# A change to a kernel

A Trainium2 kernel in raw Bass. Each change is traced through the code before it is run; then its result is given, and at the end why.

## The inputs

From the reference program:

~~~python
D_MODEL = 1024
BATCH = 1
SEQ = 128
DEPTH = 1
DEC_BATCH = 1
DEC_SEQ = 1024
PAST_LEN = 128
GRID_W = 64
D_MIX = D_MODEL
N_HEADS_A = 4
HEAD_DIM_A = 64
V_DIM_A = 2 * HEAD_DIM_A
D_ATTN = N_HEADS_A * V_DIM_A
D_RG = D_MIX - D_ATTN
RG_BLOCKS = 8
RG_BLOCK_W = D_RG // RG_BLOCKS
RG_C = 8.0
CONV_W = 4
CONV_PAD_LEFT = 2
D_FF = 2816
N_MOD = 9
D_IN = 3 * D_ATTN + 2 * D_RG
ROPE_BASE = 10000.0
QBLOCK = 128
EPS = 1e-6
kernel_name = 'hymba_diffattn_rglru_macaron_dit_step'
_drawn_inputs = setup_inputs
def setup_inputs(seed: int = 0) -> dict:
    key = jax.random.key(seed)
    ks = jax.random.split(key, 32)
    f32 = jnp.float32
    nrm = lambda kk, shape, s: jax.random.normal(kk, shape, f32) * s
    a0 = jax.random.uniform(ks[24], (DEPTH, 2, D_RG), f32, 0.9, 0.999)
    return {
        'x_prompt': nrm(ks[0], (BATCH, SEQ, D_MODEL), 1.0),
        'x_sample': nrm(ks[1], (DEC_BATCH, DEC_SEQ, D_MODEL), 1.0),
        'cache_attn_k': nrm(ks[2], (DEC_BATCH, DEPTH, PAST_LEN, N_HEADS_A, 2 * HEAD_DIM_A), 1.0),
        'cache_attn_v': nrm(ks[3], (DEC_BATCH, DEPTH, PAST_LEN, N_HEADS_A, V_DIM_A), 1.0),
        'state_rglru': nrm(ks[4], (DEC_BATCH, DEPTH, 2, D_RG), 0.5),
        'c': nrm(ks[5], (DEC_BATCH, D_MODEL), 1.0),
        'c_ctx': nrm(ks[6], (D_MODEL,), 1.0),
        'norm_g': 1.0 + nrm(ks[7], (DEPTH, 3, D_MODEL), 0.01),
        'w_mod': nrm(ks[8], (DEPTH, D_MODEL, N_MOD * D_MODEL), D_MODEL ** -0.5),
        'b_mod': nrm(ks[9], (DEPTH, N_MOD * D_MODEL), 0.01),
        'ffn_w_gate': nrm(ks[10], (DEPTH, 2, D_MODEL, D_FF), D_MODEL ** -0.5),
        'ffn_w_up': nrm(ks[11], (DEPTH, 2, D_MODEL, D_FF), D_MODEL ** -0.5),
        'ffn_w_down': nrm(ks[12], (DEPTH, 2, D_FF, D_MODEL), D_FF ** -0.5),
        'w_in': nrm(ks[13], (DEPTH, D_MODEL, D_IN), D_MODEL ** -0.5),
        'w_out': nrm(ks[14], (DEPTH, D_MIX, D_MODEL), D_MIX ** -0.5),
        'diff_lambda': nrm(ks[15], (DEPTH, 4, HEAD_DIM_A), 0.1),
        'subln_g': 1.0 + nrm(ks[16], (DEPTH, V_DIM_A), 0.01),
        'conv_w': nrm(ks[17], (DEPTH, CONV_W, D_RG), CONV_W ** -0.5),
        'conv_b': nrm(ks[18], (DEPTH, D_RG), 0.01),
        'rg_w_r': nrm(ks[19], (DEPTH, 2, RG_BLOCKS, RG_BLOCK_W, RG_BLOCK_W), RG_BLOCK_W ** -0.5),
        'rg_b_r': nrm(ks[20], (DEPTH, 2, D_RG), 0.01),
        'rg_w_i': nrm(ks[21], (DEPTH, 2, RG_BLOCKS, RG_BLOCK_W, RG_BLOCK_W), RG_BLOCK_W ** -0.5),
        'rg_b_i': nrm(ks[22], (DEPTH, 2, D_RG), 0.01),
        'rg_lambda': jnp.log(a0) - jnp.log1p(-a0),
        'final_g': 1.0 + nrm(ks[23], (D_MODEL,), 0.01),
    }
def setup_inputs(seed=0):
    import zlib
    import numpy as np
    out = dict(_drawn_inputs(seed))
    spreads = {}
    factors = {'cache_attn_k': 36.832,
     'cache_attn_v': 32.208,
     'state_rglru': 13.732,
     'norm_g': 5.923,
     'b_mod': 2.69,
     'subln_g': 200.0,
     'conv_b': 13.313,
     'rg_b_r': 48.387,
     'rg_b_i': 35.796,
     'final_g': 197.181}
    for name, (base, spread) in spreads.items():
        noise = np.random.default_rng([zlib.crc32(name.encode()), seed]).standard_normal(out[name].shape)
        drawn = base * np.exp(spread * noise) if base else spread * noise
        out[name] = __import__('jax').numpy.asarray(drawn.astype(out[name].dtype))
    for name, factor in factors.items():
        out[name] = (out[name] * factor).astype(out[name].dtype)
    return out
~~~

## The kernel

This version passes the check below. Parts that the changes do not touch are left out, as marked.

~~~python
import math
from contextlib import ExitStack
import numpy as np
import concourse.bass as bass
from concourse import mybir
F32 = mybir.dt.float32
F32R = mybir.dt.float32r
ACT = mybir.ActivationFunctionType
ALU = mybir.AluOpType
AX = mybir.AxisListType
P = 128
D = 1024
KT = D // P
CTX = 128
LAT = 1024
T = CTX + LAT
CH = 384
NC = T // CH
FF = 2816
FT = FF // P
NG = FT // 2
NH = 4
DH = 64
RGT = 4
NB_MOD = 18
# ... lines 26 to 31 stand in the diff
def chunk(c):
    return slice(c * CH, (c + 1) * CH)
def conds(c):
    if c == 0:
        return [(0, 0, CTX), (1, CTX, CH)]
    return [(1, c * CH, (c + 1) * CH)]
def build(nc, a, out):
    ctx = ExitStack()
    with ctx:
        def sem(name):
            return ctx.enter_context(nc.semaphore(name))
        def sb(name, shape, dt=F32, stack=ctx):
            return stack.enter_context(nc.sbuf_tensor("sb_" + name, shape, dt))
        ones = sb("ones", [P, P])
        mod = sb("mod", [P, 9 * KT, 2])
# ... lines 47 to 49 left out
        eps = sb("eps", [P, 1])
# ... lines 51 to 55 left out
        subg = sb("subg", [P, 1])
# ... lines 57 to 60 left out
        tmp = sb("tmp", [P, 4, CH])
        rstd = sb("rstd", [P, CH])
        acts = ExitStack()
        hH = sb("hH", [P, KT, T], F32R, acts)
        hL = sb("hL", [P, KT, T], F32R, acts)
        with ExitStack() as s:
            stage = sb("stage", [P, 2, 4, 1024], F32, s)
        with ExitStack() as s:
# ... lines 69 to 72 left out
            hidH = sb("hidH", [P, 2, T], F32R, s)
            hidL = sb("hidL", [P, 2, T], F32R, s)
            modp = sb("modp", [P, 512], F32, s)
            cs = sb("cs", [P, KT, 32], F32, s)
            cin = sb("cin", [P, KT, 2], F32, s)
            sel = sb("sel", [P, 2], F32, s)
# ... lines 79 to 101 stand in the diff
        acts.close()
        with ExitStack() as s:
            qH = sb("qH", [P, T], F32R, s)
            qL = sb("qL", [P, T], F32R, s)
            kH = sb("kH", [P, KEYS], F32R, s)
            kL = sb("kL", [P, KEYS], F32R, s)
            vHL = sb("vHL", [P, KEYS // P, 2, P], F32R, s)
# ... lines 109 to 115 stand in the diff
        cons = sem("cons")
        xin = [sem(f"xin{k}") for k in range(KT)]
        staged = [sem(f"staged{i}") for i in range(2)]
        raw_full = [sem(f"raw_full{s}") for s in range(SLOTS)]
# ... lines 120 to 146 left out
        m_ready = sem("m_ready")
        m_ev = sem("m_ev")
# ... lines 149 to 155 left out
        rg_m = sem("rg_m")
        rg_s = sem("rg_s")
        rg_y = sem("rg_y")
        acst = sem("acst")
# ... lines 160 to 167 stand in the diff
        mx_ready = sem("mx_ready")
        e_done = sem("e_done")
        pd_ready = sem("pd_ready")
        t_ready = sem("t_ready")
        t_hi = sem("t_hi")
        t_lo = sem("t_lo")
        o_ready = sem("o_ready")
        o_half = sem("o_half")
        o_done = sem("o_done")
        o_ss = sem("o_ss")
# ... lines 178 to 184 stand in the diff
        w_ready = sem("w_ready")
        w_x = sem("w_x")
        y_done = sem("y_done")
# ... lines 188 to 194 stand in the diff
        N_SMALL = 16 * len(SMALLS)
        N_ACST = 16 * 6
        FIRST = {"g0": 3, "u0": 4}
        F1 = {"m0": (0, 0), "m1": (1, 0), "m2": (2, 0), "m3": (3, 0), "g1": (4, 0),
              "u1": (0, 1), "d0": (1, 1), "d1": (2, 1), "g0": (3, 1), "u0": (4, 1)}
        F2 = {"g1": (0, 0), "u1": (1, 0), "d0": (2, 0), "d1": (0, 1), "g0": (1, 1), "u0": (2, 1)}
        used_f1 = [0, 0, 0, 1, 1]
        used_in = [2 * NG, 2 * NG, 2 * NG, 2 * NG, 2 * NG]
        used_wo = [used_in[0] + 8, used_in[1] + 8, used_in[2] + 2, used_in[3] + 2, used_in[4]]
        used_f2 = [used_wo[0] + 4, used_wo[1] + 4, used_wo[2]]
# ... lines 205 to 214 left out
        def alone(eng):
            eng.sem_inc(passed[eng is nc.vector], 1)
        @blk.sync
        def _(sp):
            def load_raw(slot, n, src):
                sp.wait_ge(raw_used[slot], n + 1)
                sp.dma_start(raw[:, slot], src).then_inc(raw_full[slot], 16)
# ... lines 222 to 232 left out
            for dst, name in SMALLS:
                sp.dma_start(dst, a[name]).then_inc(smalls, 16)
            for k in range(KT):
                sp.dma_start(x[:, k], a["x"][k]).then_inc(xin[k], 16)
            for b in range(PRE):
                if b >= 2:
                    sp.wait_ge(mod_prod, b - 1)
                sp.dma_start(stage[:, b % 2], a["w_mod"][b].rearrange("q p n -> p q n")).then_inc(staged[b % 2], 16)
# ... lines 241 to 245 left out
            load_raw(0, used_in[0], a["w_in"][0])
            load_raw(1, used_in[1], a["w_in"][1])
            sp.wait_ge(ffn[0]["x"], 3 + NG * NC * KT)
            for k in range(KT):
                sp.dma_start(xd[k], x[:, k]).then_inc(spilled, 16)
            sp.wait_ge(nrm[1]["h"], NC * KT)
            sp.dma_start(gw, a["gw"]).then_inc(gw_in, 16)
            for e in range(2, 8):
                load_raw(e % 2, used_in[e % 2] + e // 2, a["w_in"][e])
            for n in range(4):
                load_raw(2 + n % 2, used_in[2 + n % 2] + n // 2, a["w_v"][n])
            with sp.Fori(0, 4) as i:
                for f in range(2):
# ... lines 259 to 278 stand in the diff
                for f in range(2):
                    load_raw(f, i + (used_wo[f] + 1), a["w_out"][i * 2 + (2 + f)])
            load_raw(*first(1, "g0"), a["w_gate"][FT])
            load_raw(*first(1, "u0"), a["w_up"][FT])
            with sp.Fori(0, NG - 1) as i:
                ffn_loads(1, i, False)
            ffn_loads(1, NG - 1, True)
            for c in range(NC):
                for k in range(KT):
                    sp.wait_ge(y_done, c * KT + k + 1)
                    sp.dma_start(out["y"][k, :, chunk(c)], x[:, k, chunk(c)]).then_inc(y_out, 16)
            sp.wait_ge(y_out, 16 * NC * KT)
        @blk.tensor
        def _(pe):
            for z in range(2):
                pe.sem_inc(ffn[z]["u"], 6)
                pe.sem_inc(ffn[z]["d"], 24)
            def three(o, wH, wL, xH, xL, begin, end):
                pe.matmul(o, wH, xH, start=begin, stop=False)
                pe.matmul(o, wH, xL, start=False, stop=False)
                return pe.matmul(o, wL, xH, start=False, stop=end)
# ... lines 300 to 380 left out
            def in_tile(i, f, slot_n):
                pe.wait_ge(raw_used[f], slot_n + 2)
                for c in range(NC):
                    pe.wait_ge(nrm[1]["h"], (c + 1) * KT)
                    pe.wait_ge(m_ev, i * 6 + (f * NC + c + 1))
# ... lines 386 to 388 left out
                    m.then_inc(m_ready, 1)
            def gates(j):
                pe.wait_ge(xc_ready, j + 1)
                for n in range(12):
# ... lines 393 to 396 left out
                    for r in (slice(0, DH), slice(DH, P)):
                        m = pe.matmul(ps[r, 6 + n % 2, 0:CH], gw[r, w], x[r, 0, chunk(c)], start=True, stop=True,
                                      tile_position=(r.start, r.start))
# ... lines 400 to 407 left out
            pe.wait_ge(m_ev, 6 + 24)
            for hf in range(2):
                for kk in range(2):
                    pe.wait_ge(raw_used[2 + kk], used_in[2 + kk] + hf + 2)
                for t in range(T // P):
# ... lines 413 to 415 left out
                    tk = slice(t * P, (t + 1) * P)
                    for k in range(KT):
                        wv = slice((k % 4) * 256, (k % 4 + 1) * 256)
                        m = three(ps[:, n % 6, 0:256], hH[:, k, tk], hL[:, k, tk], wiH[:, k // 4, wv], wiL[:, k // 4, wv],
                                  k == 0, k == KT - 1)
                    m.then_inc(v_ready, 1)
            pe.wait_ge(v_ev, 18)
# ... lines 423 to 486 stand in the diff
            with pe.Fori(0, NG - 1) as i:
                ffn_pe(1, i)
            ffn_pe(1, NG - 1)
            pe.wait_ge(ffn[1]["x"], 3 + NG * 24)
            for c in range(NC):
                stats(3, c)
        @blk.scalar
        def _(act):
# ... lines 495 to 501 stand in the diff
                    act.wait_ge(*free)
                act.activation(dst, raw[:, slot], ACT.Copy).then_inc(w_hi, 1)
            def squares(z, c):
                s = nrm[z]
                for k in range(KT):
# ... lines 507 to 511 left out
                    act.activation(tmp[:, k % 2], x[:, k, chunk(c)], ACT.Square).then_inc(s["sq"], 1)
            def root(z, c):
# ... lines 514 to 517 left out
                act.activation(rstd[:], ps[:, 6, 0:CH], ACT.Sqrt, bias=eps[:, 0:1]).then_inc(s["sd"], 1)
            def h_hi(z, c):
                s = nrm[z]
                for k in range(KT):
                    act.wait_ge(s["hf"], c * KT + k + 1)
                    act.activation(hH[:, k, chunk(c)], tmp[:, 2 + k % 2], ACT.Copy).then_inc(s["hi"], 1)
# ... lines 524 to 533 left out
            def mod_evac(b, used):
                act.wait_ge(mod_prod, b + 1)
                if used:
                    act.sem_inc(raw_used[3], 1)
                act.activation(modp[:], ps[:, 7, :], ACT.Copy).then_inc(mod_copy, 1)
# ... lines 539 to 600 left out
            for e in range(4, 8):
                j = e - 4
                for c in range(NC):
                    act.wait_ge(m_ready, e * NC + c + 1)
                    act.activation(xg[:, j, chunk(c)], ps[:, (e % 2) * NC + c, 0:CH], ACT.Gelu_apprx_tanh).then_inc(m_ev, 1)
# ... lines 606 to 611 left out
                for n in range(12):
                    c, g = n % NC, n // NC
                    act.wait_ge(gate_ready, j * 12 + n + 1)
                    act.activation(x[:, 1 + g, chunk(c)], ps[:, 6 + n % 2, 0:CH], ACT.Sigmoid,
                                   bias=gbias[:, j, g // 2, g % 2:g % 2 + 1]).then_inc(gate_ev, 1)
                act.wait_ge(gate_ev, j * 12 + 12)
                for d in range(2):
                    act.activation(x[:, 5 + d], x[:, 1 + 2 * d], ACT.Exp, scale=glam[:, 0, 2 * j + d:2 * j + d + 1]).then_inc(rg_a, 1)
                act.wait_ge(rg_a, 2 * j + 2)
                for d in range(2):
                    act.activation(x[:, 1 + 2 * d], x[:, 1 + 2 * d], ACT.Tanh,
                                   scale=glam[:, 1, 2 * j + d:2 * j + d + 1]).then_inc(rg_e, 1)
                for d in range(2):
                    act.wait_ge(rg_m, 2 * j + d + 1)
                    act.activation(x[:, 1 + 2 * d], x[:, 1 + 2 * d], ACT.Sqrt).then_inc(rg_s, 1)
# ... lines 627 to 632 left out
            act.wait_ge(rg_y, RGT)
            def qk_pair(i, last):
                for f in range(2):
                    for c in range(NC):
                        act.wait_ge(m_ready, i * 6 + (24 + f * NC + c + 1))
                        alone(act)
                        act.activation(x[:, i * 2 + f, chunk(c)], ps[:, f * NC + c, 0:CH], ACT.Copy).then_inc(m_ev, 1)
                    if not last:
                        cast(wiH[:, f], f, i + (used_in[f] + 5))
            with act.Fori(0, 3) as i:
                qk_pair(i, False)
# ... lines 644 to 707 stand in the diff
            act.wait_ge(w_x, 6 + 24)
            norm(2)
            with act.Fori(0, NG - 1) as i:
                ffn_act(1, i, False)
# ... lines 712 to 715 left out
        def _(dve):
            chain = [0]
            def link(ins):
                chain[0] += 1
                ins.then_inc(step, 1)
                dve.wait_ge(step, chain[0])
            def lo(dst, slot, n, hi, count):
                dve.wait_ge(w_hi, count)
                dve.tensor_tensor(dst, raw[:, slot], hi.bitcast(F32), ALU.subtract).then_inc(raw_used[slot], 1)
            def flat(w):
                return w.rearrange("p k n -> p (k n)")
            for s in range(SLOTS):
                dve.sem_inc(raw_used[s], 1)
            for z in range(2):
                dve.sem_inc(ffn[z]["prod"], 2)
                dve.sem_inc(ffn[z]["x"], 3)
# ... lines 732 to 738 stand in the diff
            dve.memset(cs[:], 0.0).then_inc(cons, 1)
            dve.wait_ge(smalls, N_SMALL)
            g0, g1 = glam[:, 0], glam[:, 1]
            lt = hout[:].rearrange("p a b -> p (a b)")
            link(dve.tensor_scalar(lt, g0, -1.0, 0.0, ALU.mult, ALU.max))
            link(dve.tensor_scalar(g1, g0, -1.0, None, ALU.mult))
            link(dve.tensor_tensor(g1, g0, g1, ALU.min))
# ... lines 746 to 761 left out
            def mod_add(b):
                dve.wait_ge(mod_sum, b + 1)
                at = slice(4 * b, 4 * b + 4) if isinstance(b, int) else bass.ds(b * 4, 4)
                dve.tensor_tensor(mod[:, at], ps[:, 7, 0:8].rearrange("p (n c) -> p n c", c=2), bmod[:, at],
                                  ALU.add).then_inc(mod_done, 1)
# ... lines 767 to 811 left out
            def ffn_dve(z, i, last, w0):
# ... lines 813 to 827 left out
                def add(c):
# ... lines 829 to 856 left out
            whi_in = 2 + 6 * NG - 2
# ... lines 858 to 870 left out
            for j in range(RGT):
# ... lines 872 to 879 left out
                dve.sem_inc(xc_ready, 1)
# ... lines 881 to 887 left out
                for d in range(2):
                    dve.wait_ge(rg_e, 2 * j + d + 1)
                    link(dve.tensor_tensor(x[:, 7], x[:, 5 + d], x[:, 5 + d], ALU.mult))
                    dve.scalar_tensor_tensor(x[:, 1 + 2 * d], x[:, 7], 1.0, x[:, 1 + 2 * d], ALU.add,
                                             ALU.mult).then_inc(rg_m, 1)
# ... lines 893 to 903 left out
                link(dve.tensor_tensor(x[:, 1], x[:, 1], x[:, 3], ALU.add))
                dve.wait_ge(m_ev, 6 + 3 * (e + 1))
                dve.tensor_tensor(xr[:, j], x[:, 1], xg[:, j], ALU.mult).then_inc(rg_y, 1)
            for hf in range(2):
                for t in range(9):
                    n = hf * 9 + t
                    dve.wait_ge(v_ready, n + 1)
                    dve.tensor_copy(v[:, t, hf * 256:(hf + 1) * 256], ps[:, n % 6, 0:256]).then_inc(v_ev, 1)
                for kk in range(2):
                    if hf == 0:
# ... lines 914 to 1026 stand in the diff
                lo(flat(guL[:, 0, j]), slot, n, flat(guH[:, 0, j]), whi_f2 + j + 1)
            dve.wait_ge(w_x, 6 + 24)
            for c in range(NC):
                apply(2, c)
            with dve.Fori(0, NG - 1) as i:
# ... lines 1032 to 1034 left out
            for c in range(NC):
                dve.wait_ge(nrm[3]["sd"], c + 1)
                link(dve.reciprocal(rstd[:], rstd[:]))
                for k in range(KT):
                    xt = x[:, k, chunk(c)]
                    dve.scalar_tensor_tensor(xt, xt, fg[:, k:k + 1], rstd[:], ALU.mult, ALU.mult).then_inc(y_done, 1)
                dve.wait_ge(y_done, (c + 1) * KT)
                dve.sem_inc(nrm[3]["h"], KT)
# ... lines 1043 to 1057 left out
def kernel(x_prompt, x_sample, cache_attn_k, cache_attn_v, state_rglru, c, c_ctx, norm_g, w_mod, b_mod,
# ... lines 1059 to 1065 left out
    cos, sin = rope_tables()
# ... lines 1067 to 1112 left out
~~~

## The check

Each version is built for the chip and then run in the instruction-level simulator with its race detector on. The run must end, and the outputs must be finite and agree with the reference within bounds. A version can fail by a data race, a semaphore race, a deadlock, NaN or inf, wrong values, a read of memory that it has not written, or a refusal by the build. The simulator fills memory that was never written with NaN and refuses most reads of bytes that still belong to an earlier tile.

## Change 1, to the kernel above

~~~diff
--- before.py
+++ after.py
@@ -26,6 +26,10 @@
 PRE = NB_MOD - NG
 SLOTS = 5
 EPS = 1e-6
+KEY_TILES = [1] + [9] * 8
+GROUP0 = [0] + [1 + 3 * t for t in range(9)]
+GROUPS = GROUP0[9]
+MIX_ORDER = (4, 5, 6, 7, 0, 1, 2, 3)
 LAM_INIT = 0.8 - 0.6 * math.exp(0.0)
 KEYS = T + 128
 GRID_W = 64
@@ -79,23 +83,24 @@
         mid = ExitStack()
         v = sb("v", [P, T // P, 512], F32, mid)
         xr = sb("xr", [P, RGT, T], F32, mid)
-        xg = sb("xg", [P, RGT, T], F32, mid)
         with ExitStack() as s:
+            xg = sb("xg", [P, RGT, T], F32, s)
             wiH = sb("wiH", [P, 2, 1024], F32R, s)
             wiL = sb("wiL", [P, 2, 1024], F32R, s)
         with ExitStack() as s:
             cosT = sb("cosT", [P, LAT], F32, s)
             sinT = sb("sinT", [P, LAT], F32, s)
+            swp = sb("swp", [P, LAT], F32, s)
             vc = sb("vc", [P, 512], F32, s)
             kc = sb("kc", [P, NH, P], F32, s)
             ident = sb("ident", [P, P], F32, s)
+            dl = sb("dl", [P, 4, DH], F32, s)
             mx = sb("mx", [P, 2, 2], F32, s)
             nmx = sb("nmx", [P, 2, 2], F32, s)
-            sums = sb("sums", [P, 2, 2], F32, s)
-            rec = sb("rec", [P, 2, 2], F32, s)
-            coef = sb("coef", [P, 2], F32, s)
-            ss = sb("ss", [P, 16], F32, s)
-            dl = sb("dl", [P, 4, DH], F32, s)
+            sums = sb("sums", [P, 3, 2], F32, s)
+            rec = sb("rec", [P, 3, 2], F32, s)
+            coef = sb("coef", [P, 3], F32, s)
+            ss = sb("ss", [P, NH, 9], F32, s)
             lams = sb("lams", [P, 4], F32, s)
             nlam = sb("nlam", [P, 1], F32, s)
         mid.close()
@@ -109,7 +114,6 @@
             pr = sb("pr", [P, 2, 2, T], F32, s)
             pTH = sb("pTH", [P, 2, 9, P], F32R, s)
             pTL = sb("pTL", [P, 2, 9, P], F32R, s)
-            rot = sb("rot", [P, T], F32, s)
         xd = nc.dram_tensor("x_spilled", [KT, P, T], F32, kind="Internal").ap()
         ps = ctx.enter_context(nc.psum_tensor("ps", [P, 8, 512], F32))
         smalls = sem("smalls")
@@ -160,8 +164,7 @@
         outs = sem("outs")
         lam_p = sem("lam_p")
         lam_e = sem("lam_e")
-        pp_c = sem("pp_c")
-        pp_f = sem("pp_f")
+        roped = sem("roped")
         pp_hi = sem("pp_hi")
         pp_lo = sem("pp_lo")
         s_ready = sem("s_ready")
@@ -178,7 +181,6 @@
         o_sd = sem("o_sd")
         o_nrm = sem("o_nrm")
         ot_ready = sem("ot_ready")
-        ot_done = sem("ot_done")
         mix_hi = sem("mix_hi")
         mix_lo = sem("mix_lo")
         xback = sem("xback")
@@ -188,7 +190,6 @@
         passed = [sem(f'passed{e}') for e in range(2)]
         y_out = sem("y_out")
         gw = tmp[:].rearrange("p a b -> p (a b)")[:, 0:1024]
-        o9 = tmp[:].rearrange("p a b -> p (a b)")[:, 0:T]
         SMALLS = ((cin[:], "c"), (bmod[:], "bmod"), (ng[:], "ng"), (fg[:], "fg"), (convw[:], "convw"),
                   (convb[:], "convb"), (gbias[:], "gbias"), (glam[:, 0], "glam"), (h0[:], "h0"),
                   (subg[:], "subg"), (sel[:], "sel"))
@@ -259,20 +260,19 @@
                     load_raw(f, i + (used_in[f] + 4), a["w_in"][i * 2 + (8 + f)])
             sp.wait_ge(rg_y, RGT)
             sp.dma_start(out["h"], hout[:]).then_inc(outs, 16)
+            for dst, name in ((cosT, "cos"), (sinT, "sin"), (vc, "vc"), (ident, "ident")):
+                sp.dma_start(dst[:], a[name]).then_inc(acst, 16)
+            sp.dma_start(kc[:], a["kc"].rearrange("h p t -> p h t")).then_inc(acst, 16)
+            sp.dma_start(dl[:].rearrange("p a b -> p (a b)"), a["dl"].partition_broadcast(P)).then_inc(acst, 16)
             sp.wait_ge(v_ev, 18)
             sp.dma_start(out["v"], v[:, 0]).then_inc(outs, 16)
             sp.wait_ge(m_ev, 6 + 16 * NC)
             sp.dma_start(out["k"].rearrange("h p t -> p h t"), x[:, 4:8, 0:CTX]).then_inc(outs, 16)
-            sp.wait_ge(m_ready, 16 * NC)
-            for dst, name in ((cosT, "cos"), (sinT, "sin"), (vc, "vc"), (ident, "ident")):
-                sp.dma_start(dst[:], a[name]).then_inc(acst, 16)
-            sp.dma_start(kc[:], a["kc"].rearrange("h p t -> p h t")).then_inc(acst, 16)
-            sp.dma_start(dl[:].rearrange("p a b -> p (a b)"), a["dl"].partition_broadcast(P)).then_inc(acst, 16)
             load_raw(0, used_wo[0], a["w_out"][0])
             load_raw(1, used_wo[1], a["w_out"][1])
             sp.wait_ge(outs, 48)
             sp.wait_ge(spilled, 16 * KT)
-            sp.wait_ge(mix_lo, NC * KT)
+            sp.wait_ge(pp_lo, NH * 5)
             for k in range(KT):
                 sp.dma_start(x[:, k], xd[k]).then_inc(xback, 16)
             with sp.Fori(0, 3) as i:
@@ -423,64 +423,79 @@
             with pe.Fori(0, 4) as i:
                 for f in range(2):
                     in_tile(i + 4, f, i + (used_in[f] + 4))
-            def scores(q, k0, k1):
-                parts = [(c, min(CH, k1 - k0 - c * CH)) for c in range(-(-(k1 - k0) // CH))]
-                for c, w in parts:
+            def scores(q, m):
+                k0, k1 = (0, CTX) if q == 0 else (CTX, KEYS)
+                r = slice(m * DH, (m + 1) * DH)
+                for c in range(-(-(k1 - k0) // CH)):
+                    w = min(CH, k1 - k0 - c * CH)
                     kk = slice(k0 + c * CH, k0 + c * CH + w)
                     for j, (A, B) in enumerate(((qH, kH), (qH, kL), (qL, kH))):
-                        for m in range(2):
-                            r = slice(m * DH, (m + 1) * DH)
-                            mm = pe.matmul(ps[:, 3 * m + c, 0:w], A[r, q * P:(q + 1) * P], B[r, kk],
-                                           start=j == 0, stop=j == 2, tile_position=(m * DH, 0))
-                            if j == 2 and (c, w) == parts[-1]:
-                                mm.then_inc(s_ready, 1)
+                        mm = pe.matmul(ps[:, 3 * m + c, 0:w], A[r, q * P:(q + 1) * P], B[r, kk],
+                                       start=j == 0, stop=j == 2, tile_position=(m * DH, 0))
+                mm.then_inc(s_ready, 1)
+            def group(hd, t, g):
+                nk = KEY_TILES[t]
+                if 3 * g >= nk:
+                    return
+                if g == 0:
+                    pe.wait_ge(pd_ready, hd * 9 + (t + 1))
+                pe.wait_ge(t_lo, hd * GROUPS + (GROUP0[t] + g + 1))
+                for k in range(3 * g, min(3 * g + 3, nk)):
+                    m = pe.transpose(ps[:, 6, (k % 3) * P:(k % 3 + 1) * P], pr[:, t % 2, 0, k * P:(k + 1) * P],
+                                     ident[:])
+                m.then_inc(t_ready, 1)
+            def values(hd, t):
+                nk = KEY_TILES[t]
+                pe.wait_ge(t_lo, hd * GROUPS + (GROUP0[t + 1] + 1))
+                pe.wait_ge(o_done, hd * 9 + (t + 2))
+                for k in range(nk):
+                    rhs = vHL[:, 0 if t == 0 else 1 + k].rearrange("p a b -> p (a b)")
+                    pe.matmul(ps[:, 7, 0:256], pTH[:, t % 2, k], rhs, start=k == 0, stop=False)
+                    m = pe.matmul(ps[:, 7, 0:256], pTL[:, t % 2, k], rhs, start=False, stop=k == nk - 1)
+                m.then_inc(o_ready, 1)
             pe.wait_ge(m_ev, 6 + 48)
             pe.wait_ge(acst, N_ACST)
             with pe.Fori(0, NH) as hd:
-                pe.wait_ge(pp_lo, hd * 7 + 7)
-                for n in range(10):
-                    if n < 9:
-                        if n > 0:
-                            pe.wait_ge(e_done, hd * 18 + 2 * n)
-                        scores(n, *((0, CTX) if n == 0 else (CTX, KEYS)))
-                    if n == 0:
-                        continue
-                    t = n - 1
-                    nk = 1 if t == 0 else 9
-                    groups = 1 if t == 0 else 3
-                    g0 = 0 if t == 0 else 1 + 3 * (t - 1)
-                    pe.wait_ge(pd_ready, hd * 9 + (t + 1))
-                    if t == 0:
-                        pe.wait_ge(ot_done, hd * 3 + 1)
-                    for g in range(groups):
-                        pe.wait_ge(t_lo, hd * 25 + (g0 + g + 1))
-                        for k in range(3 * g, min(3 * g + 3, nk)):
-                            m = pe.transpose(ps[:, 6, (k % 3) * P:(k % 3 + 1) * P], pr[:, t % 2, 0, k * P:(k + 1) * P],
-                                             ident[:])
-                        m.then_inc(t_ready, 1)
-                    pe.wait_ge(t_lo, hd * 25 + (g0 + groups + 1))
-                    pe.wait_ge(o_done, hd * 9 + (t + 2))
-                    for k in range(nk):
-                        rhs = vHL[:, 0 if t == 0 else 1 + k].rearrange("p a b -> p (a b)")
-                        pe.matmul(ps[:, 7, 0:256], pTH[:, t % 2, k], rhs, start=k == 0, stop=False)
-                        m = pe.matmul(ps[:, 7, 0:256], pTL[:, t % 2, k], rhs, start=False, stop=k == nk - 1)
-                    m.then_inc(o_ready, 1)
-                pe.wait_ge(o_nrm, hd + 1)
-                for g in range(3):
-                    pe.wait_ge(ot_done, hd * 3 + (g + 1))
-                    for k in range(3):
-                        m = pe.transpose(ps[:, 6, k * P:(k + 1) * P], tmp[:, g, k * P:(k + 1) * P], ident[:])
-                    m.then_inc(ot_ready, 1)
-            pe.wait_ge(mix_lo, NC * KT)
-            with pe.Fori(0, 4) as i:
+                pe.wait_ge(pp_lo, hd * 5 + 3)
+                for n in range(11):
+                    for m in range(2):
+                        if n < 9:
+                            if n > 0:
+                                pe.wait_ge(e_done, hd * 18 + (2 * n + m - 1))
+                            scores(n, m)
+                        if 0 < n < 10:
+                            group(hd, n - 1, m)
+                    if n == 2:
+                        pe.wait_ge(pp_lo, hd * 5 + 5)
+                    if n > 1:
+                        values(hd, n - 2)
+                    if 0 < n < 10:
+                        group(hd, n - 1, 2)
+            def out_chunk(i, c):
                 for f in range(2):
                     pe.wait_ge(raw_used[f], i + (used_wo[f] + 2))
-                    for c in range(NC):
-                        pe.wait_ge(w_x, i * 6 + (f * NC + c + 1))
-                        for k in range(KT):
-                            m = three(ps[:, f * NC + c, 0:CH], wiH[:, f, k * P:(k + 1) * P], wiL[:, f, k * P:(k + 1) * P],
-                                      hH[:, k, chunk(c)], hL[:, k, chunk(c)], k == 0, k == KT - 1)
-                        m.then_inc(w_ready, 1)
+                    pe.wait_ge(w_x, i * 6 + (c * 2 + f + 1))
+                    for n, k in enumerate(MIX_ORDER):
+                        m = three(ps[:, f * NC + c, 0:CH], wiH[:, f, k * P:(k + 1) * P], wiL[:, f, k * P:(k + 1) * P],
+                                  hH[:, k, chunk(c)], hL[:, k, chunk(c)], n == 0, n == KT - 1)
+                    m.then_inc(w_ready, 1)
+            for c in range(NC):
+                for hd in range(NH):
+                    n = c * NH + hd
+                    pe.wait_ge(o_nrm, n + 1)
+                    if n >= 2:
+                        pe.wait_ge(mix_lo, (n - 2) // NH * KT + RGT + (n - 2) % NH + 1)
+                    for k in range(3):
+                        m = pe.transpose(ps[:, 6 + n % 2, k * P:(k + 1) * P], v[:, c * 3 + k, hd * P:(hd + 1) * P],
+                                         ident[:])
+                    m.then_inc(ot_ready, 1)
+                if c:
+                    out_chunk(0, c - 1)
+            pe.wait_ge(mix_lo, NC * KT)
+            out_chunk(0, NC - 1)
+            with pe.Fori(0, 3) as i:
+                for c in range(NC):
+                    out_chunk(i + 1, c)
             for c in range(NC):
                 stats(2, c)
             pe.wait_ge(w_x, 6 + 24)
@@ -495,7 +510,7 @@
             for z in range(2):
                 act.sem_inc(ffn[z]["silu"], 2)
             act.sem_inc(m_ev, 6)
-            act.sem_inc(ot_done, 1)
+            act.sem_inc(o_ss, 1)
             def cast(dst, slot, n, free=None):
                 act.wait_ge(raw_full[slot], n * 16 + 16)
                 if free is not None:
@@ -644,64 +659,68 @@
             qk_pair(3, True)
             act.wait_ge(m_ev, 6 + 48)
             act.wait_ge(m_ready, 48)
+            for e in range(2):
+                cast(wiH[:, e], e, used_wo[e])
             act.wait_ge(acst, N_ACST)
             act.wait_ge(lam_p, 1)
             act.activation(lams[:, 2:4], lams[:, 0:2], ACT.Exp).then_inc(lam_e, 1)
+            def p_hi(hd, t, g):
+                w = min(3, KEY_TILES[t] - 3 * g)
+                if w > 0:
+                    act.wait_ge(t_ready, hd * GROUPS + (GROUP0[t] + g + 1))
+                    act.activation(pTH[:, t % 2, 3 * g:3 * g + w].rearrange("p k n -> p (k n)"), ps[:, 6, 0:w * P],
+                                   ACT.Copy).then_inc(t_hi, 1)
+            def exps(hd, n, m):
+                act.wait_ge(mx_ready, hd * 18 + (2 * n + m + 1))
+                if n == 0:
+                    src, dst = ps[:, 3 * m, 0:CTX], pr[:, 0, m, 0:CTX]
+                else:
+                    src = ps[:, 3 * m:3 * m + 3, 0:CH]
+                    dst = pr[:, n % 2, m].rearrange("p (c t) -> p c t", c=NC)
+                act.activation(dst, src, ACT.Exp, bias=nmx[:, n % 2, m:m + 1],
+                               accum_out=sums[:, n % 3, m:m + 1]).then_inc(e_done, 1)
+            act.wait_ge(roped, KT)
             with act.Fori(0, NH) as hd:
-                act.activation(pr[:, 0, 0, 0:LAT], x[:, hd + 4, CTX:T], ACT.Copy).then_inc(pp_c, 1)
-                act.activation(pr[:, 0, 1, 0:LAT], x[:, hd, CTX:T], ACT.Copy).then_inc(pp_c, 1)
+                act.activation(kH[:, 0:T], x[:, hd + 4], ACT.Copy).then_inc(pp_hi, 1)
+                act.activation(kH[:, T:KEYS], kc[:, hd], ACT.Copy).then_inc(pp_hi, 1)
+                act.activation(qH[:], x[:, hd], ACT.Copy, scale=DH ** -0.5).then_inc(pp_hi, 1)
                 act.activation(vHL[:, 0:9, 0], v[:, :, bass.ds(hd * P, P)], ACT.Copy).then_inc(pp_hi, 1)
                 act.activation(vHL[:, 9, 0], vc[:, bass.ds(hd * P, P)], ACT.Copy).then_inc(pp_hi, 1)
-                act.activation(kH[:, 0:CTX], x[:, hd + 4, 0:CTX], ACT.Copy).then_inc(pp_hi, 1)
-                act.activation(kH[:, T:KEYS], kc[:, hd], ACT.Copy).then_inc(pp_hi, 1)
-                act.activation(qH[:, 0:CTX], x[:, hd, 0:CTX], ACT.Copy).then_inc(pp_hi, 1)
-                for j, dst in enumerate((kH, qH)):
-                    act.wait_ge(pp_f, hd * 2 + (j + 1))
-                    act.activation(dst[:, CTX:T], pr[:, 0, j, 0:LAT], ACT.Copy).then_inc(pp_hi, 1)
-                for n in range(10):
-                    if n < 9:
-                        act.wait_ge(mx_ready, hd * 9 + (n + 2))
-                        if n == 0:
-                            act.wait_ge(pp_lo, hd * 7 + 7)
-                        for m in range(2):
-                            if n == 0:
-                                src, dst = ps[:, 3 * m, 0:CTX], pr[:, 0, m, 0:CTX]
-                            else:
-                                src = ps[:, 3 * m:3 * m + 3, 0:CH]
-                                dst = pr[:, n % 2, m].rearrange("p (c t) -> p c t", c=NC)
-                            act.activation(dst, src, ACT.Exp, bias=nmx[:, n % 2, m:m + 1], scale=DH ** -0.5,
-                                           accum_out=sums[:, n % 2, m:m + 1]).then_inc(e_done, 1)
-                    if n == 0:
-                        continue
-                    t = n - 1
-                    nk = 1 if t == 0 else 9
-                    groups = 1 if t == 0 else 3
-                    g0 = 0 if t == 0 else 1 + 3 * (t - 1)
-                    for g in range(groups):
-                        act.wait_ge(t_ready, hd * 25 + (g0 + g + 1))
-                        w = min(3, nk - 3 * g)
-                        act.activation(pTH[:, t % 2, 3 * g:3 * g + w].rearrange("p k n -> p (k n)"), ps[:, 6, 0:w * P],
-                                       ACT.Copy).then_inc(t_hi, 1)
-                    act.wait_ge(o_ready, hd * 9 + (t + 1))
-                    act.activation(tmp[:, t // 3, (t % 3) * P:(t % 3 + 1) * P], ps[:, 7, 0:P], ACT.Copy,
-                                   scale=rec[:, t % 2, 0:1]).then_inc(o_half, 1)
-                act.wait_ge(o_ss, hd + 1)
-                act.activation(ss[:, 0:9], ss[:, 0:9], ACT.Sqrt, bias=eps[:, 0:1], scale=1.0 / P).then_inc(o_sd, 1)
-                for g in range(3):
-                    act.wait_ge(ot_ready, hd * 3 + (g + 1))
-                    alone(act)
-                    act.activation(x[:, hd, g * CH:(g + 1) * CH], ps[:, 6, 0:CH], ACT.Copy,
-                                   scale=subg[:, 0:1]).then_inc(ot_done, 1)
-            act.wait_ge(ot_done, 1 + 12)
-            for k in range(KT):
-                src = x[:, k] if k < 4 else xr[:, k - 4]
-                for c in range(NC):
-                    act.activation(hH[:, k, chunk(c)], src[:, chunk(c)], ACT.Copy).then_inc(mix_hi, 1)
-            for e in range(2):
-                cast(wiH[:, e], e, used_wo[e])
+                for n in range(12):
+                    for m in range(2):
+                        if 0 < n < 10:
+                            p_hi(hd, n - 1, m)
+                        if n < 9:
+                            exps(hd, n, m)
+                    if 2 <= n < 11:
+                        t = n - 2
+                        act.wait_ge(o_ready, hd * 9 + (t + 1))
+                        act.wait_ge(o_done, hd * 9 + (t + 1))
+                        act.activation(tmp[:, t % 2, 0:P], ps[:, 7, 0:P], ACT.Copy,
+                                       scale=rec[:, t % 3, 0:1]).then_inc(o_half, 1)
+                    if 0 < n < 10:
+                        p_hi(hd, n - 1, 2)
+                    if n >= 3:
+                        t = n - 3
+                        act.wait_ge(o_done, hd * 9 + (t + 3))
+                        act.wait_ge(o_ss, hd * 9 + (t + 1))
+                        alone(act)
+                        act.activation(tmp[:, 2, 0:P], v[:, t, bass.ds(hd * P, P)], ACT.Square,
+                                       accum_out=ss[:, hd, t:t + 1]).then_inc(o_ss, 1)
+            act.wait_ge(o_ss, 1 + NH * 9)
+            act.activation(ss[:], ss[:], ACT.Sqrt, bias=eps[:, 0:1], scale=1.0 / P).then_inc(o_sd, 1)
+            for c in range(NC):
+                for k in MIX_ORDER:
+                    if k < NH:
+                        n = c * NH + k
+                        act.wait_ge(ot_ready, n + 1)
+                        act.activation(hH[:, k, chunk(c)], ps[:, 6 + n % 2, 0:CH], ACT.Copy,
+                                       scale=subg[:, 0:1]).then_inc(mix_hi, 1)
+                    else:
+                        act.activation(hH[:, k, chunk(c)], xr[:, k - 4, chunk(c)], ACT.Copy).then_inc(mix_hi, 1)
             with act.Fori(0, 3) as i:
                 for f in range(2):
-                    cast(wiH[:, f], f, i + (used_wo[f] + 1), (w_ready, i * 6 + (3 * f + 3)))
+                    cast(wiH[:, f], f, i + (used_wo[f] + 1), (w_ready, i * 6 + (5 + f)))
             act.wait_ge(mix_lo, NC * KT)
             for j, w in enumerate(("g0", "u0")):
                 cast(guH[:, 0, j].rearrange("p k n -> p (k n)"), *first(1, w))
@@ -732,7 +751,6 @@
                 dve.sem_inc(ffn[z]["hidlo"], 2)
             dve.sem_inc(t_lo, 1)
             dve.sem_inc(o_done, 2)
-            dve.sem_inc(mx_ready, 1)
             dve.sem_inc(w_x, 6)
             dve.memset(ones[:], 1.0 / D).then_inc(cons, 1)
             dve.memset(eps[:], EPS).then_inc(cons, 1)
@@ -914,113 +932,122 @@
                         lo(wiL[:, kk], 2 + kk, None, wiH[:, kk], whi_in + 11 + kk)
                     else:
                         lo(wiL[:, kk], kk, None, wiH[:, kk], whi_in + 13 + kk)
-            with dve.Fori(0, 3) as i:
-                for f in range(2):
-                    lo(wiL[:, f], f, None, wiH[:, f], i * 2 + (whi_in + 15 + f))
             dve.wait_ge(acst, N_ACST)
             for j in range(2):
                 link(dve.tensor_tensor(dl[:, 2 * j], dl[:, 2 * j], dl[:, 2 * j + 1], ALU.mult))
                 link(dve.tensor_reduce(lams[:, j:j + 1], dl[:, 2 * j], AX.X, ALU.add))
             dve.sem_inc(lam_p, 1)
+            swap = [(p + 16) % 32 for p in range(32)]
+            for e in range(KT):
+                if e < 6:
+                    lo(wiL[:, e % 2], e % 2, None, wiH[:, e % 2], whi_in + 15 + e)
+                dve.wait_ge(m_ev, 6 + 24 + 3 * (e + 1))
+                xt = x[:, e, CTX:T]
+                link(dve.stream_shuffle(swp[:], xt, swap))
+                link(dve.tensor_tensor(xt, xt, cosT[:], ALU.mult))
+                link(dve.tensor_tensor(swp[:], swp[:], sinT[:], ALU.mult))
+                link(dve.tensor_tensor(xt, xt, swp[:], ALU.add))
+            dve.sem_inc(roped, KT)
+            whi_wo = whi_in + 20
+            for e in range(2):
+                lo(wiL[:, e], e, None, wiH[:, e], whi_wo + e + 1)
             dve.wait_ge(lam_e, 1)
             link(dve.tensor_tensor(nlam[:], lams[:, 3:4], lams[:, 2:3], ALU.subtract))
             link(dve.tensor_scalar(nlam[:], nlam[:], -LAM_INIT, None, ALU.add))
             chain0 = chain[0]
-            STEPS = 44
-            swap = [(p + 16) % 32 for p in range(32)]
-            dve.wait_ge(m_ev, 6 + 48)
+            STEPS = 36
             with dve.Fori(0, NH) as hd:
                 k_in = [0]
                 def hlink(ins):
                     k_in[0] += 1
                     ins.then_inc(step, 1)
                     dve.wait_ge(step, hd * STEPS + (chain0 + k_in[0]))
-                for j in range(2):
-                    dve.wait_ge(pp_c, hd * 2 + (j + 1))
-                    alone(dve)
-                    hlink(dve.stream_shuffle(pr[:, 1, j, 0:LAT], pr[:, 0, j, 0:LAT], swap))
-                    hlink(dve.tensor_tensor(pr[:, 0, j, 0:LAT], pr[:, 0, j, 0:LAT], cosT[:], ALU.mult))
-                    hlink(dve.tensor_tensor(pr[:, 1, j, 0:LAT], pr[:, 1, j, 0:LAT], sinT[:], ALU.mult))
-                    dve.tensor_tensor(pr[:, 0, j, 0:LAT], pr[:, 0, j, 0:LAT], pr[:, 1, j, 0:LAT],
-                                      ALU.add).then_inc(pp_f, 1)
-                dve.wait_ge(pp_f, hd * 2 + 2)
-                at = bass.ds(hd * P, P)
-                for j, (dst, src, hi) in enumerate((
-                        (vHL[:, 0:9, 1], v[:, :, at], vHL[:, 0:9, 0]), (vHL[:, 9, 1], vc[:, at], vHL[:, 9, 0]),
-                        (kL[:, 0:CTX], x[:, hd + 4, 0:CTX], kH[:, 0:CTX]), (kL[:, T:KEYS], kc[:, hd], kH[:, T:KEYS]),
-                        (qL[:, 0:CTX], x[:, hd, 0:CTX], qH[:, 0:CTX]),
-                        (kL[:, CTX:T], pr[:, 0, 0, 0:LAT], kH[:, CTX:T]), (qL[:, CTX:T], pr[:, 0, 1, 0:LAT], qH[:, CTX:T]))):
-                    dve.wait_ge(pp_hi, hd * 7 + (j + 1))
-                    dve.tensor_tensor(dst, src, hi.bitcast(F32), ALU.subtract).then_inc(pp_lo, 1)
-                for n in range(10):
-                    if n > 0:
-                        t = n - 1
-                        w = CTX if t == 0 else T
-                        dve.wait_ge(e_done, hd * 18 + (2 * t + 2))
-                        dve.wait_ge(o_done, hd * 9 + (t + 1))
-                        hlink(dve.reciprocal(rec[:, t % 2], sums[:, t % 2]))
-                        hlink(dve.scalar_tensor_tensor(coef[:, t % 2:t % 2 + 1], sums[:, t % 2, 0:1], nlam[:, 0:1],
-                                                       rec[:, t % 2, 1:2], ALU.mult, ALU.mult))
-                        dve.scalar_tensor_tensor(pr[:, t % 2, 0, 0:w], pr[:, t % 2, 1, 0:w], coef[:, t % 2:t % 2 + 1],
-                                                 pr[:, t % 2, 0, 0:w], ALU.mult, ALU.add).then_inc(pd_ready, 1)
-                    if n < 9:
-                        dve.wait_ge(mx_ready, hd * 9 + (n + 1))
-                        for m in range(2):
-                            dve.wait_ge(s_ready, hd * 18 + (2 * n + m + 1))
-                            src = ps[:, 3 * m, 0:CTX] if n == 0 else ps[:, 3 * m:3 * m + 3, 0:CH]
-                            ax = AX.X if n == 0 else AX.XY
-                            hlink(dve.tensor_reduce(mx[:, n % 2, m:m + 1], src, ax, ALU.max))
-                        dve.tensor_scalar(nmx[:, n % 2], mx[:, n % 2], -DH ** -0.5, None, ALU.mult).then_inc(mx_ready, 1)
-                    if n == 0:
-                        continue
-                    nk = 1 if t == 0 else 9
-                    g0_ = 0 if t == 0 else 1 + 3 * (t - 1)
-                    for g in range(1 if t == 0 else 3):
-                        dve.wait_ge(t_hi, hd * 25 + (g0_ + g + 1))
-                        w = min(3, nk - 3 * g)
+                def maxima(n, m):
+                    dve.wait_ge(s_ready, hd * 18 + (2 * n + m + 1))
+                    src = ps[:, 3 * m, 0:CTX] if n == 0 else ps[:, 3 * m:3 * m + 3, 0:CH]
+                    hlink(dve.tensor_reduce(mx[:, n % 2, m:m + 1], src, AX.X if n == 0 else AX.XY, ALU.max))
+                    dve.tensor_scalar(nmx[:, n % 2, m:m + 1], mx[:, n % 2, m:m + 1], -1.0, None,
+                                      ALU.mult).then_inc(mx_ready, 1)
+                def p_lo(t, g):
+                    w = min(3, KEY_TILES[t] - 3 * g)
+                    if w > 0:
+                        dve.wait_ge(t_hi, hd * GROUPS + (GROUP0[t] + g + 1))
                         at_k = slice(3 * g, 3 * g + w)
                         dve.tensor_tensor(flat(pTL[:, t % 2, at_k]), ps[:, 6, 0:w * P],
                                           flat(pTH[:, t % 2, at_k]).bitcast(F32), ALU.subtract).then_inc(t_lo, 1)
-                    o = tmp[:, t // 3, (t % 3) * P:(t % 3 + 1) * P]
-                    dve.wait_ge(o_half, hd * 9 + (t + 1))
-                    dve.scalar_tensor_tensor(o, ps[:, 7, P:2 * P], rec[:, t % 2, 0:1], o, ALU.mult,
-                                             ALU.add).then_inc(o_done, 1)
-                dve.wait_ge(o_done, hd * 9 + 11)
-                hlink(dve.tensor_tensor(rot[:], o9, o9, ALU.mult))
-                dve.tensor_reduce(ss[:, 0:9], rot[:].rearrange("p (t n) -> p t n", t=9), AX.X, ALU.add).then_inc(o_ss, 1)
-                dve.wait_ge(o_sd, hd + 1)
-                hlink(dve.reciprocal(ss[:, 0:9], ss[:, 0:9]))
-                for t in range(9):
-                    o = tmp[:, t // 3, (t % 3) * P:(t % 3 + 1) * P]
-                    m = dve.tensor_scalar(o, o, ss[:, t:t + 1], None, ALU.mult)
-                m.then_inc(o_nrm, 1)
-                assert k_in[0] == STEPS
+                def difference(t):
+                    w = CTX if t == 0 else T
+                    r = t % 3
+                    dve.wait_ge(e_done, hd * 18 + (2 * t + 2))
+                    hlink(dve.reciprocal(rec[:, r], sums[:, r]))
+                    hlink(dve.scalar_tensor_tensor(coef[:, r:r + 1], sums[:, r, 0:1], nlam[:, 0:1],
+                                                   rec[:, r, 1:2], ALU.mult, ALU.mult))
+                    dve.scalar_tensor_tensor(pr[:, t % 2, 0, 0:w], pr[:, t % 2, 1, 0:w], coef[:, r:r + 1],
+                                             pr[:, t % 2, 0, 0:w], ALU.mult, ALU.add).then_inc(pd_ready, 1)
+                at = bass.ds(hd * P, P)
+                for j, (dst, src, hi) in enumerate((
+                        (kL[:, 0:T], x[:, hd + 4], kH[:, 0:T]), (kL[:, T:KEYS], kc[:, hd], kH[:, T:KEYS]),
+                        (qL[:], x[:, hd], qH[:]),
+                        (vHL[:, 0:9, 1], v[:, :, at], vHL[:, 0:9, 0]), (vHL[:, 9, 1], vc[:, at], vHL[:, 9, 0]))):
+                    dve.wait_ge(pp_hi, hd * 5 + (j + 1))
+                    if j == 2:
+                        m = dve.scalar_tensor_tensor(dst, src, DH ** -0.5, hi.bitcast(F32), ALU.mult, ALU.subtract)
+                    else:
+                        m = dve.tensor_tensor(dst, src, hi.bitcast(F32), ALU.subtract)
+                    m.then_inc(pp_lo, 1)
+                for n in range(11):
+                    for m in range(2):
+                        if n < 9:
+                            maxima(n, m)
+                        if 0 < n < 10:
+                            p_lo(n - 1, m)
+                    if n < 9:
+                        difference(n)
+                    if n >= 2:
+                        t = n - 2
+                        dve.wait_ge(o_half, hd * 9 + (t + 1))
+                        dve.scalar_tensor_tensor(v[:, t, at], ps[:, 7, P:2 * P], rec[:, t % 3, 0:1], tmp[:, t % 2, 0:P],
+                                                 ALU.mult, ALU.add).then_inc(o_done, 1)
+                    if 0 < n < 10:
+                        p_lo(n - 1, 2)
+                assert k_in[0] == STEPS, k_in
             chain[0] += NH * STEPS
-            dve.wait_ge(ot_done, 1 + 12)
-            for k in range(KT):
-                src = x[:, k] if k < 4 else xr[:, k - 4]
+            dve.wait_ge(o_sd, 1)
+            link(dve.reciprocal(ss[:], ss[:]))
+            def sub_norm(c):
+                for hd in range(NH):
+                    for t in range(3 * c, 3 * c + 3):
+                        o = v[:, t, hd * P:(hd + 1) * P]
+                        m = dve.tensor_scalar(o, o, ss[:, hd, t:t + 1], None, ALU.mult)
+                    m.then_inc(o_nrm, 1)
+            sub_norm(0)
+            for c in range(NC):
+                for j, k in enumerate(MIX_ORDER):
+                    dve.wait_ge(mix_hi, c * KT + j + 1)
+                    hi = hH[:, k, chunk(c)].bitcast(F32)
+                    if k < NH:
+                        m = dve.scalar_tensor_tensor(hL[:, k, chunk(c)], ps[:, 6 + (c * NH + k) % 2, 0:CH], subg[:, 0:1], hi,
+                                                     ALU.mult, ALU.subtract)
+                    else:
+                        m = dve.tensor_tensor(hL[:, k, chunk(c)], xr[:, k - 4, chunk(c)], hi, ALU.subtract)
+                    m.then_inc(mix_lo, 1)
+                    if j == RGT - 1 and c + 1 < NC:
+                        sub_norm(c + 1)
+            def w_add(i):
                 for c in range(NC):
-                    dve.wait_ge(mix_hi, k * NC + c + 1)
-                    dve.tensor_tensor(hL[:, k, chunk(c)], src[:, chunk(c)], hH[:, k, chunk(c)].bitcast(F32),
-                                      ALU.subtract).then_inc(mix_lo, 1)
-            whi_wo = whi_in + 20
-            for e in range(2):
-                lo(wiL[:, e], e, None, wiH[:, e], whi_wo + e + 1)
-            def w_add(i, f):
-                for c in range(NC):
-                    dve.wait_ge(w_ready, i * 6 + (f * NC + c + 1))
-                    for cond, b, e in conds(c):
-                        xt = x[:, i * 2 + f, b:e]
-                        m = dve.scalar_tensor_tensor(xt, ps[:, f * NC + c, b - c * CH:e - c * CH],
-                                                     mod[:, i * 2 + (5 * KT + f), cond:cond + 1], xt, ALU.mult, ALU.add)
-                    m.then_inc(w_x, 1)
+                    for f in range(2):
+                        dve.wait_ge(w_ready, i * 6 + (2 * c + f + 1))
+                        for cond, b, e in conds(c):
+                            xt = x[:, i * 2 + f, b:e]
+                            m = dve.scalar_tensor_tensor(xt, ps[:, f * NC + c, b - c * CH:e - c * CH],
+                                                         mod[:, i * 2 + (5 * KT + f), cond:cond + 1], xt, ALU.mult, ALU.add)
+                        m.then_inc(w_x, 1)
             dve.wait_ge(xback, 16 * KT)
             with dve.Fori(0, 3) as i:
+                w_add(i)
                 for f in range(2):
-                    w_add(i, f)
                     lo(wiL[:, f], f, None, wiH[:, f], i * 2 + (whi_wo + 3 + f))
-            for f in range(2):
-                w_add(3, f)
+            w_add(3)
             whi_f2 = whi_wo + 8
             for j, w in enumerate(("g0", "u0")):
                 slot, n = first(1, w)
~~~

### Trace

1. Hunks in diff order.
 - Constants: `KEY_TILES` (9 entries), `GROUP0`, `GROUPS`, `MIX_ORDER`.
 - SBUF: `xg` moves from `mid` into the gate-phase stack; `swp` is added; `sums`, `rec`, `coef` go to 3 slots; `ss` becomes `[P, NH, 9]`; `rot` goes.
 - Semaphores: `pp_c`, `pp_f`, `ot_done` go; `roped` comes.
 - SP: the constant loads move to just after `rg_y`; the x reload waits on `pp_lo` >= 20.
 - PE: scores per map, transposes of group g interleaved, values one trip later, output transposes from `v`, chunk-major output projection.
 - ACT: early `w_out` casts, prescaled q, `Square` with `accum_out`, mixed-order `hH` writes.
 - DVE: in-place rope on x, new pipeline, `sub_norm`, chunk-major `w_add`.

2. Constants. `GROUP0` = [0, 1, 4, 7, 10, 13, 16, 19, 22, 25], so `GROUPS` = 25, as before. `KEY_TILES[0]` = 1 and the rest 9; group 0 of t=0 counts 1, t=1 starts at 1. They agree.

3. Space. `xg` occupied 4*1152*4 = 18432 bytes through all of mid. In the second stack it is gone, while `swp` adds 4096. The attention stack after `mid.close()` shrinks by 4608. Whether `v`, `xr` and the attention tensors truly coexist matters: `mid.close()` precedes the stack of `qH`, `pr`, `pTH`. That last stack starts at or above where the closed `acts` stood. In the printed order `acts.close()` comes after `mid.close()`, and then `qH`, `kH`, `vHL`, `pr` are placed over the acts region, which is `hH` and `hL`. Sizes: `qH`+`qL` 9216, `kH`+`kL` 10240, `vHL` 10240, `pr` 18432, `pTH`+`pTL` 18432. Sum 66560 bytes. `hH`+`hL` = 2*8*1152*4 = 73728. The attention tensors fit inside acts and do not reach `v`, `xr`. So the attention region aliases `hH` and `hL`.

4. Does the alias cause a race? `hH` for the mix is written by ACT while attention buffers may be read. The first ACT mix copy is after `act.wait_ge(o_ss, 1 + NH * 9)`. The last `o_ss` follows `o_done` for t=8 of head 3 (value 9*3+11 = 38, all of them). `o_done` for the last t follows `o_ready`, so PE values are complete, hence all `pTH`, `pTL`, `vHL` reads. DVE reads of `pr` finished before `pd_ready`, which PE waited on. DVE reads of `kH` finished before scores. It is ordered transitively, and `hL` writes come later still.

5. Start of attention over the old `hH`. `kH` writes wait `roped` >= 8, raised after DVE passes `m_ev` 6+48, meaning all `m_ready` and all PE reads of `hH`. ACT itself also waits `m_ready` 48.

6. New loads into the `xg` region. `cosT` at offset 0 of the second stack lies where `xg` now lies, 18432 bytes; `wiH`, `wiL` follow at 18432 to 34816. The second stack: `cosT` 0-4096, `sinT` -8192, `swp` -12288, `vc` -14336, `kc` -16384, `ident` -16896, `dl` -17920, then `mx` 16, `nmx` 16, `sums` 24, `rec` 24, `coef` 12, `ss` 144, `lams` 16, `nlam` 4: 256 in sum, or 18176. Even with 32-byte padding (`mx` 32, `nmx` 32, `sums` 32, `rec` 32, `coef` 32, `ss` 160, `lams` 32, `nlam` 32 = 384) it ends at 18304, below 18432. So the set fits in `xg` without touching `wiH`, which is still in use by q/k casts. `sp.wait_ge(rg_y, RGT)` puts the last `xg` read before the loads. ACT writes to `xg` precede those reads through `m_ev`.

7. Rope. ACT writes `x[:, i*2+f, chunk]` with `m_ev`; for tile e DVE waits 6+24+3*(e+1). At e=0 that is 33, at e=7, 54. Base 6 plus 24 for eight tiles is 30, so 33 is tile 0's three copies. `stream_shuffle` reads `xt` and writes `swp`; the earlier `swp` read was linked. Columns CTX:T only; `out["k"]` reads 0:CTX of tiles 4..7, and the rope does not touch it. Do heads match? K tiles 4..7 use `x[:, hd+4]`. The old code roped the same columns. The mask of 32 entries is unchanged.

8. Interleaved `lo` in that loop: e<6 with `whi_in + 15 + e`, slot e%2. The previous Fori gave i*2+f+15: same values. Deadlock? Cast for the next tile is issued by ACT after tile f's copies with `not last`, i=0..2, six casts. At e=0 DVE waits w_hi for the cast issued after tile 0's copies; ACT waits only `m_ready` and `raw_full`, and PE's `in_tile` needs tiles already cast. `lo` comes before the `m_ev` wait of e, so e=0 `lo` serves tile 2. Does the `lo` for e overwrite `wiL[f]` while PE reads tile e? The cast follows `m_ready` for tile e. Ordered.

9. `lam_p`: DVE waits `acst` first, which now depends on `rg_y` only. SP next waits `v_ev` 18, produced by DVE before `acst`. The SP order is `rg_y`, constants, `v_ev`: no cycle. The `h` store reads `hout` and is unchanged. ACT waits `acst` after q/k casts, DVE before; SP's q/k raw loads were issued before. SP `load_raw(0, used_wo[0])` waits `raw_used`, met after the fifth `lo`, then casts. `w_out` casts: ACT after `m_ready` 48, writes `wiH`; `whi_in+20` counts 14+6=20, plus e+1. Casts now before attention, and `w_hi` order stays. `lo` for `w_out` precedes `lam_e`, which ACT reaches after the casts. No cycle.

10. `x` reload: SP waits `pp_lo` 20, all four heads' reads of x by DVE. ACT reads of `x` came with `pp_hi` that DVE waited on. Is x read afterwards? Attention output goes to `v`, transposes read `v`. `xr` is separate. Good. `pr` reads no x.

11. DVE writes `v[:, t, at]` in the loop with in-head original V. Readers: ACT `vHL` copy (`pp_hi` 4), DVE `lo` j=3, and the `out["v"]` DMA of `v[:, 0]`. First write, t=0 head 0 at n=2. Is the DMA ordered before? SP issues it with `outs` and waits `outs` 48 only before the x reload. Nothing in DVE, ACT or PE waits on `outs`, `xback` comes after the loop, and `acst` was issued before the DMA. Could another path exist? `load_raw(0, used_wo[0], …)` is issued after the v and k stores, and DVE waits w_hi of that cast; but this proves issue order, not that the v DMA finished reading. The Trainium skill (DMA: Bandwidth & Descriptors) says DMA completion is not FIFO per issuing engine; its ordering within one ring covers starts and reads only within a single SDMA engine's queue.

12. Follow the k store similarly: it reads `x[:, 4:8, 0:CTX]`; rope writes CTX:T, and the reload waits `outs`. Safe. The v store reads `v[:, 0, 0:512]`, partitions all 128; DVE writes `v[:, 0, 0:128]` at head 0, n=2. In the old version `v` was never rewritten, since results lay in `tmp`, and the only later guard was `outs` for x. So the write-after-read pair is new. The left-out lines (300-380, 858-870, 1032-1034) are elsewhere in time and cannot guard: the DVE lines between `acst` and the write are all printed in the diff.

13. PE bank checks, briefly. Scores bank 3m+c; `scores(n, m)` waits e_done 2n+m-1: for n=1,m=0 that is 1 (map 0 exps of n=0), for m=1, 2. Good. DVE maxima read the same bank earlier than ACT, ordered by `mx_ready`. Bank 7: ACT reads `ps[:,7,0:P]`, DVE reads after `o_half`, PE waits `o_done` t+2. Bank 6: group waits `t_lo`.

14. `pr[:, t%2]` reuse: exps(n+1 parity) at n=2 writes slot 0 while transposes of t=0 read it; ACT first did `p_hi(1, 0)` and earlier t=0 groups, so its `t_ready` covers it. For n=3, m=0 writes slot 1 map 0: t=1's groups 0 and 1 and 2 were handled at n=2. Good. Map 1 is read by difference before `pd_ready`. `tmp[:, t%2]` rewrite waits `o_done` t+1, meaning t-2 done plus t-1... with base 2, t+1 means t-1 outputs, covering t-2. `Square` waits o_done t+3.

15. Weighing. Values, counts and space hold as traced. The remaining open item is step 11: DVE overwrites `v[:, 0]` while nothing waits for the v output DMA. On real timing the DMA likely finishes long before, but the race detector asks for an order. Data values would then still be right, so the forecast is a data race, with a smaller chance that the detector credits an indirect order by queue.

Verdict before the run: it fails with a data race (chance of passing: 24 in 100).

### Result

The version deadlocked.

~~~text
DeadlockException: Deadlock detected!
simulate(): machine quiescent with 9 timeline(s) still parked — deadlock:
  Core 0: SP waits for DVE, DVE waits for SP.
  The program has branches, so an instruction said to be still to come may never run.
  Core 0: SP is stuck at I-9044 (FusedRegOps, just before kernel.py:222): raw_used0 (Sem117) is 28 and must be >= 29. DVE I-7715 (TensorTensor, kernel.py:743) would add 1, but comes 5 instructions after I-7705, where DVE is stuck; 8 more instructions would add to it.
  Core 0: DVE is stuck at I-7705 (TensorTensor, kernel.py:937): acst (Sem185) is 0 and must be >= 96. SP I-232 (DMACopy, kernel.py:264) would add 16, but comes 7 instructions after I-9044, where SP is stuck; 5 more instructions would add to it.
  Core 0: PL is stuck at I-9033 (EventSemaphore): barrier_Pool_Activation_PE_DVE_SP_gather (Sem96) is 0 and must be >= 4. SP I-9030 (Drain, just after kernel.py:289) would add 1, but comes 84 instructions after I-9044, where SP is stuck; 3 more instructions would add to it.
  Core 0: PE is stuck at I-2807 (EventSemaphore, just before kernel.py:297): raw_used0 (Sem117) is 28 and must be >= 29. DVE I-7715 (TensorTensor, kernel.py:743) would add 1, but comes 5 instructions after I-7705, where DVE is stuck; 8 more instructions would add to 
~~~

## Trying a fix

SP is stuck in `load_raw` with `raw_used0` at 28 and 29 needed: `used_in[0]` is 22, so trip 2 of the q/k loop wants 22+4+2+1. That increment is the `lo` of e=0 in the rope loop, but DVE is stuck before it at line 937, the first `dl` multiply, behind `acst` >= 96. The six `acst` loads stand after SP's q/k loop, so the cycle closes. Before the change all six `lo` calls preceded the `acst` wait; moving them behind it set off the fault, and step 9 wrongly took the q/k loads as issued. PE waits for the same 29. The repair must issue the constants before the q/k loads, after `rg_y` frees `xg`. Hoisting that block on SP keeps the rope interleaved with the q/k tiles; moving the `lo` calls back would not.

~~~diff
--- before.py
+++ after.py
@@ -256,7 +256,4 @@
             for n in range(4):
                 load_raw(2 + n % 2, used_in[2 + n % 2] + n // 2, a["w_v"][n])
-            with sp.Fori(0, 4) as i:
-                for f in range(2):
-                    load_raw(f, i + (used_in[f] + 4), a["w_in"][i * 2 + (8 + f)])
             sp.wait_ge(rg_y, RGT)
             sp.dma_start(out["h"], hout[:]).then_inc(outs, 16)
@@ -265,4 +262,7 @@
             sp.dma_start(kc[:], a["kc"].rearrange("h p t -> p h t")).then_inc(acst, 16)
             sp.dma_start(dl[:].rearrange("p a b -> p (a b)"), a["dl"].partition_broadcast(P)).then_inc(acst, 16)
+            with sp.Fori(0, 4) as i:
+                for f in range(2):
+                    load_raw(f, i + (used_in[f] + 4), a["w_in"][i * 2 + (8 + f)])
             sp.wait_ge(v_ev, 18)
             sp.dma_start(out["v"], v[:, 0]).then_inc(outs, 16)
~~~

`acst` then rises without any q/k load, and each `lo` frees the slot for a later load. The new risk is that q/k loads now wait for `rg_y`; the gate phase likely needs none of them, since their casts need `wiH` after the v matmuls. The hidden risk is the `v` store of step 11. The later `w_out` loads, whose full count reaches DVE through the casts, order it ring by ring if both spread over the same engines. Chance of passing: 66 in 100.

The patched version passed the check.

The run confirms that the cycle is gone and that nothing else in the check fails; the patched version was not run on a chip. The patch cures the fault. It gives up an overlap: the loads of `w_in[8]` and `w_in[9]` could be issued during the gate phase and now wait for `rg_y`. The try's "must issue the constants before the q/k loads" was too strict. By the counts, only the loads of trips 2 and 3 need a `lo` behind the `acst` wait, so the constants could stand after trip 0 and leave these two loads where they were. That the gate phase needs neither was partly a guess at left-out lines, which the ended run bears out. Putting the six `lo` calls back before the `acst` wait would also cure it, at the cost of the interleaved rope.

## Why change 1 failed

The deciding rule comes from the code and the message: each queue stops at an unmet wait whose increment lies behind the other's unmet wait. The old DVE code ran its six `lo` calls before the `acst` wait, and that protected this same SP loop, whose later loads need those calls. The patch breaks the cycle because `rg_y` needs nothing behind the `acst` wait. A chip would hang too; this was not run.

The trace in hindsight. Step 9 said "SP's q/k raw loads were issued before" and let `acst` depend on `rg_y` only, as if all eight loads could be issued. Walking the Fori gives waits of 27, 28, 29 and 30 on slot 0, and the last two need a `lo` behind DVE's `acst` wait. So its "no cycle" for the SP order was wrong, and step 15 wrongly kept step 11 as the only open item. Step 8 asked about deadlock in the same loop but checked only casts and PE, and left out SP.

The data race that step 15 forecast from step 11 did not come true: the patched version keeps those lines and the race detector reported nothing. DVE's `lo` of the first `w_out` tiles precedes the write to `v`. It needs the full completion count of loads issued on SP after the v store. Within one ring a later packet's write comes after an earlier packet's read. That likely orders the overwrite, if both transfers spread over the same engines; the shape of `out["v"]` is not printed. Step 11 cited the rule on reads within one queue but did not apply it to the v store, whose only hazard is an unfinished read.

To carry over. When a wait on one engine is moved ahead of buffer-freeing increments, count the slot waits of the loading queue trip by trip. Check that the DMAs meeting the moved wait do not sit behind a load that needs those increments.
